# A change to a kernel

A Trainium2 kernel in raw Bass. Each change is traced through the code before it is run; then its result is given, and at the end why.

## The inputs

From the reference program:

~~~python
D_MODEL = 1024
BATCH = 1
SEQ = 1024
DEPTH = 1
DEC_BATCH = 8
DEC_SEQ = 1
PAST_LEN = 512
PAGE_SIZE = 128
D_MIX = D_MODEL
D_GROUP = D_MIX // 4
HEAD_DIM = D_GROUP // 4
H_FOX = D_GROUP // HEAD_DIM
H_NSA = D_GROUP // HEAD_DIM
G_NSA = 2
H_MEM = D_GROUP // HEAD_DIM
D_FOX = H_FOX * HEAD_DIM
D_NSA = H_NSA * HEAD_DIM
D_POOL = D_GROUP
D_MEMX = H_MEM * HEAD_DIM
KV_NSA = G_NSA * HEAD_DIM
POOL_WINDOWS = (2, 4, 8, 16)
N_POOL_GROUPS = len(POOL_WINDOWS)
POOL_GW = D_POOL // N_POOL_GROUPS
POOL_BUF = max(POOL_WINDOWS) - 1
N_MEM = 256
NSA_BLOCK = 64
NSA_TOPN = 16
NSA_WINDOW = 512
NSA_CMP_HID = 256
Q_BLOCK = 128
FGT_BIAS_MEAN = 3.0
RMS_EPS = 1e-6
NEG_INF = -1e30
FORCE_SCORE = 1e4
D_IN = 3 * D_FOX + H_FOX + D_NSA + 6 * KV_NSA + 3 * H_NSA + D_POOL + D_MEMX + D_MIX
kernel_name = "hymba_fox_nsa_pool_decoder_step"
F32 = jnp.float32
_drawn_inputs = setup_inputs
def setup_inputs(seed: int = 0) -> dict:
    key = jax.random.key(seed)
    k = jax.random.split(key, 24)
    n_pages = PAST_LEN // PAGE_SIZE
    n_used = DEC_BATCH * n_pages
    n_phys = n_used + max(1, n_used // 4)
    w_buf = min(NSA_WINDOW, PAST_LEN)
    def nrm(kk, shape, s=1.0):
        return s * jax.random.normal(kk, shape, F32)
    return {
        "x_prompt": nrm(k[0], (BATCH, SEQ, D_MODEL)),
        "x_sample": nrm(k[1], (DEC_BATCH, DEC_SEQ, D_MODEL)),
        "cache_fox_kv": nrm(k[2], (DEPTH, n_phys, PAGE_SIZE, 2, H_FOX, HEAD_DIM)),
        "cache_fox_lf": jax.nn.log_sigmoid(FGT_BIAS_MEAN + nrm(k[3], (DEPTH, n_phys, PAGE_SIZE, H_FOX))),
        "cache_nsa_kv": nrm(k[4], (DEPTH, n_phys, PAGE_SIZE, 4, G_NSA, HEAD_DIM)),
        "state_nsa_win": nrm(k[5], (DEPTH, DEC_BATCH, w_buf, 2, G_NSA, HEAD_DIM)),
        "state_pool": nrm(k[6], (DEPTH, DEC_BATCH, POOL_BUF, D_POOL)),
        "cache_mem_kv": nrm(k[7], (DEPTH, DEC_BATCH, N_MEM, 2, H_MEM, HEAD_DIM)),
        "page_table": jax.random.permutation(k[8], n_phys)[:n_used].reshape(DEC_BATCH, n_pages).astype(jnp.int32),
        "mem_prompt": nrm(k[9], (BATCH, N_MEM, D_MODEL)),
        "norm_g": 1.0 + nrm(k[10], (DEPTH, D_MODEL), 0.05),
        "w_in": nrm(k[11], (DEPTH, D_MODEL, D_IN), D_MODEL ** -0.5),
        "b_fgt": FGT_BIAS_MEAN + nrm(k[12], (DEPTH, H_FOX), 0.5),
        "nsa_pe": nrm(k[13], (DEPTH, 2, NSA_BLOCK, HEAD_DIM), 0.1),
        "nsa_w1": nrm(k[14], (DEPTH, 2, NSA_BLOCK * HEAD_DIM, NSA_CMP_HID), (NSA_BLOCK * HEAD_DIM) ** -0.5),
        "nsa_w2": nrm(k[15], (DEPTH, 2, NSA_CMP_HID, HEAD_DIM), (NSA_CMP_HID / 2.0) ** -0.5),
        "pool_w": nrm(k[16], (DEPTH, N_POOL_GROUPS, POOL_GW, POOL_GW), POOL_GW ** -0.5),
        "pool_scale": 1.0 + nrm(k[17], (DEPTH, D_POOL), 0.1),
        "w_mem_kv": nrm(k[18], (DEPTH, D_MODEL, 2 * D_MEMX), D_MODEL ** -0.5),
        "w_out": nrm(k[19], (DEPTH, D_MIX, D_MODEL), D_MIX ** -0.5),
        "final_g": 1.0 + nrm(k[20], (D_MODEL,), 0.05),
    }
def setup_inputs(seed=0):
    import zlib
    import numpy as np
    out = dict(_drawn_inputs(seed))
    spreads = {}
    factors = {'cache_fox_lf': 4.847, 'nsa_pe': 4.883}
    for name, (base, spread) in spreads.items():
        noise = np.random.default_rng([zlib.crc32(name.encode()), seed]).standard_normal(out[name].shape)
        drawn = base * np.exp(spread * noise) if base else spread * noise
        out[name] = jnp.asarray(drawn.astype(out[name].dtype))
    for name, factor in factors.items():
        out[name] = (out[name] * factor).astype(out[name].dtype)
    return out
~~~

## The kernel

This version passes the check below. Parts that the changes do not touch are left out, as marked.

~~~python
from contextlib import ExitStack
import concourse.bass as bass
from concourse import mybir
F32 = mybir.dt.float32
F32R = mybir.dt.float32r
BF16 = mybir.dt.bfloat16
I32 = mybir.dt.int32
ALU = mybir.AluOpType
ACT = mybir.ActivationFunctionType
AX = mybir.AxisListType
P = 128
D = 1024
# ... lines 13 to 15 left out
TT = T + NB
NQ = T // P
H = 4
DH = 64
# ... lines 20 to 22 left out
PAST = 512
NPG = PAST // P
NMEM = 256
# ... lines 26 to 37 left out
TILES = [("memk", 0, 0), ("memk", 1, 128), ("memv", 0, 256), ("memv", 1, 384),
# ... lines 39 to 45 left out
TILES += [("z", j, C_Z + 128 * j) for j in range(8)]
NT = len(TILES)
AT = {(w, j): m for m, (w, j, _) in enumerate(TILES)}
DVE_TAKES = [sum(1 for w, _, _ in TILES[:m] if w not in ("z", "gate")) for m in range(NT + 1)]
VSI = {("foxv", 0): 0, ("foxv", 1): 1, ("kc", 0): 2, ("vc", 0): 3, ("vs", 0): 4, ("vw", 0): 5,
       ("pool", 0): 6, ("pool", 1): 7}
KNI = {"foxk": 0, "ks": 4, "kw": 6}
QNI = {"foxq": 0, "nsaq": 4, "memq": 8}
# ... lines 54 to 60 stand in the diff
           for h in range(H) for i in order[i2:i2 + 2]]
    both = [u for a, b in zip(sel, win) for u in (a, b)]
    return mem, fox, both
MEM_U, FOX_U, NSA_U = attention_units()
UNITS = MEM_U + FOX_U + NSA_U
G0 = [0]
for _u in UNITS:
    G0.append(G0[-1] + (_u[4] + 3) // 4)
# ... lines 69 to 81 left out
         ("project", 21), ("pool_last", 0), ("project", 22), ("pool_last", 1), ("project", 23),
         ("pool_map", 0), ("project", 24), ("project", 25), ("pool_map", 1), ("sample_new", 0), ("sample_keys", 0),
         ("sample_values", 0), ("mix", 0)]
PHASE = [(0, len(MEM_U)), (len(MEM_U), len(MEM_U) + len(FOX_U)), (len(MEM_U) + len(FOX_U), len(UNITS))]
ZK = AT["z", 3]
KEY_JOBS = [[range(10 * i + a, 10 * i + b) for a, b in ((0, 4), (4, 7), (7, 10))] for i in range(4)]
def ahead(u):
    return 4 if UNITS[u][0] == "mem" else 2
# ... lines 90 to 96 stand in the diff
    return g // 2
def build(nc, x_p, x_s, c_fox, c_lf, c_nsa, st_win, st_pool, c_mem, ptab, mem_p, norm_g, w_in, b_f, pe_, w1,
          w2, pool_w, pool_s, w_mem, w_out, fin_g,
          y_p, y_s, o_foxkv, o_lf, o_nsakv, o_nsawin, o_pool, o_memkv, o_foxkv_s, o_lf_s, o_nsakv_s, o_win_s,
          o_pool_s):
    with ExitStack() as ctx:
        def sb(name, shape, dt=F32):
            return ctx.enter_context(nc.sbuf_tensor(name, shape, dt))
# ... lines 105 to 112 left out
        AUG = sb("AUG", [P, 8, TT])
        XT = sb("XT", [P, TT])
        NAT = sb("NAT", [P, NQ * 512])
        VW = sb("VW", [P, NQ * P])
        KW = sb("KW", [P, 4 * P])
        PP = sb("PP", [P, 4 * 1024])
        OB = sb("OB", [P, 4096 + NJ * (R_ALL + 1)])
        ident = sb("ident", [P, P])
        identb = sb("identb", [P, P], BF16)
        m_diag = sb("m_diag", [P, P], BF16)
        m_win = sb("m_win", [P, P], BF16)
        m_cmp = sb("m_cmp", [P, NQ, NCB], BF16)
        seen0 = sb("seen0", [P, NCB])
# ... lines 126 to 132 stand in the diff
        QNs, KNs = QKN[0:DH], QKN[DH:P, 0:8]
        VS = sb("VS", [P, 8, NB])
        KCa = sb("KCa", [DH + 2, 2, NCB])
        KCs = sb("KCs", [P, NB * SCB])
        VCP = sb("VCP", [96, 2 * P])
        VCs = VCP[0:NB * SCB, 0:P]
        pes = VCP[64:96, :].rearrange("p (k c) -> p k c", k=2)
# ... lines 140 to 150 left out
        XC = cs
# ... lines 152 to 160 left out
        mth, mtl = hh[:, :, T - NMEM:T], hl[:, :, T - NMEM:T]
        TH = WH[:, :, :, :].rearrange("p s k c -> p (s k c)")
        TL = WL[:, :, :, :].rearrange("p s k c -> p (s k c)")
        nat = NAT[:, :].rearrange("p (t c) -> p t c", t=NQ)
        vw = VW[:, :].rearrange("p (t c) -> p t c", t=NQ)
        kw = KW[:, :].rearrange("p (t c) -> p t c", t=4)
        o_nat = OB[:, 0:8192].rearrange("p (g t c) -> p g t c", g=4, t=NQ)
# ... lines 168 to 171 left out
        def pair_slot(q):
            if q < 16:
                where = PP[:, q * 256:(q + 1) * 256]
# ... lines 175 to 179 left out
        w1s = PP[:, :].rearrange("p (s j e) -> p s j e", s=2, j=8)
        HS = KW[:, 0:2 * R_ALL].rearrange("p (a r) -> p a r", a=2)
        PS = ctx.enter_context(nc.psum_tensor("PS", [P, 8, 512], F32))
        def bk(i):
            return PS[:, i, :]
        def flat(b0, blocks):
            if blocks <= 4:
                return bk(b0)[:, 0:blocks * P]
            return PS[:, b0:b0 + 2, :].rearrange("p a c -> p (a c)")[:, 0:blocks * P]
# ... lines 189 to 197 left out
        def nat_place(what, j):
            return {"memk": (nat, P * j), "memv": (nat, 256 + P * j), "foxk": (nat, P * j),
                    "foxv": (nat, 256 + P * j), "kc": (nat, 0), "vc": (nat, P), "ks": (nat, 256),
                    "vs": (nat, 384), "kw": (kw, 0), "vw": (vw, 0)}[what]
# ... lines 202 to 234 left out
        s_S = sem("s_S")
        s_nm = sem("s_nm")
        s_P = sem("s_P")
        s_pT = sem("s_pT")
        s_cD = sem("s_cD")
        s_cA = sem("s_cA")
        s_pv = sem("s_pv")
        s_on = sem("s_on")
# ... lines 243 to 245 left out
        s_v = sem("s_v")
        s_a = sem("s_a")
# ... lines 248 to 291 left out
        ring = PP[:, :].rearrange("p (s c) -> p s c", s=4)
# ... lines 293 to 311 left out
        X = OB[:, OT0:OT0 + PAST + 1]
        poolp = OB[0:15, OT0 + 520:OT0 + 776]
        PSUMS = OB[0:NB, OT0 + 776:OT0 + 1032]
        STP = [PP[0:NB, 3152:3216], PP[0:NB, 3216:3408], PP[0:NB, 3408:3856], NAT[0:NB, 3096:4056]]
        POOLD = NAT[:, 0:2048].rearrange("p (j t) -> p j t", j=2)
        v_ring = [XT[:, 0:1024], PP[:, 2048:2560], PP[:, 2560:3072], PP[:, 3072:3584]]
        XW = WR[:, :, :, :].rearrange("p s k c -> p s (k c)")
        def wo_raw(j):
            if j % 4 < 2:
                return WR[:, (NT + j) % 2, :, :]
            return PP[:, (j % 2) * 1024:(j % 2 + 1) * 1024].rearrange("p (k c) -> p k c", k=KC)
# ... lines 323 to 325 left out
        def _(pe):
            mm, tr = nc.tensor.matmul, nc.tensor.transpose
            nA, nD = [0], [0]
            def job_a():
# ... lines 330 to 332 left out
                return bk(6)
            def job_d():
# ... lines 335 to 337 left out
                return bk(7)
# ... lines 339 to 341 left out
            def item(i):
# ... lines 343 to 351 left out
                for k in range(KC):
                    last = tr(bk(2 * (i % 2) + k // 4)[:, (k % 4) * P:(k % 4) * P + rows],
                              src[:, k * P:(k + 1) * P], ident[0:rows, 0:rows])
                last.then_inc(s_itT, 1)
            def passes(out, lhs, rhs, k, between=None):
                mm(out, lhs[0], rhs[0], start=(k == 0), stop=False)
                if between:
                    next(between, None)
                mm(out, lhs[0], rhs[1], start=False, stop=False)
                if between:
                    next(between, None)
                return mm(out, lhs[1], rhs[0], start=False, stop=(k == KC - 1))
            def project(m):
# ... lines 365 to 370 left out
                if what in ("memk", "memv"):
                    for k in range(KC):
                        last = passes(bk(4 + s)[:, 0:NMEM], (WH[:, s, k, :], WL[:, s, k, :]),
                                      (mth[:, k, :], mtl[:, k, :]), k)
                else:
                    for c in range(3):
                        for k in range(KC):
                            t = slice(c * CH, (c + 1) * CH)
                            last = passes(bk(3 * s + c)[:, 0:CH], (WH[:, s, k, :], WL[:, s, k, :]),
                                          (hh[:, k, t], hl[:, k, t]), k)
                last.then_inc(s_proj, 1)
            def project_chunk(m, c):
# ... lines 383 to 387 left out
                for k in range(KC):
                    last = passes(bk(1 + c)[:, 0:CH], (WH[:, s, k, :], WL[:, s, k, :]), (hh[:, k, t], hl[:, k, t]), k)
# ... lines 390 to 393 left out
            def natural(m):
# ... lines 395 to 398 left out
                for side, tiles in enumerate(halves):
                    out = job_a() if side == 0 else job_d()
                    for n, t in enumerate(tiles):
                        if what in ("memk", "foxk", "ks", "kw"):
                            slot = 4 + {"memk": 2 * TILES[m][1], "foxk": 2 * TILES[m][1], "ks": 0, "kw": 2}[what]
                            for a in range(2):
                                last = tr(out[:, n * P + a * DH:n * P + a * DH + DH],
                                          AUG[0:DH, slot + a, t * P:(t + 1) * P], ident[0:DH, 0:DH])
                        else:
                            last = tr(out[:, n * P:(n + 1) * P], XT[:, t * P:(t + 1) * P], ident[:, :])
# ... lines 409 to 422 stand in the diff
                    n = min(4, nk - c)
                    inside = [b for b in masks if c <= b < c + n]
                    last = mm(bk(s0 + c // 4)[:, 0:n * P], AUG[0:rows, h, i * P:(i + 1) * P],
                              AUG[0:rows, slot, (k0 + c) * P:(k0 + c + n) * P], start=True, stop=not inside)
                    for b in inside:
                        last = mm(bk(s0 + c // 4)[:, (b - c) * P:(b - c + 1) * P], identb[:, :], masks[b][:, :],
                                  start=False, stop=(b == inside[-1]))
                last.then_inc(s_S, 1)
            def transpose_p(u):
                nk = UNITS[u][4]
                pe.wait_ge(s_P, u + 1)
                for c in range(0, nk, 4):
# ... lines 435 to 437 left out
                    for b in range(c, min(c + 4, nk)):
                        last = tr(bk(4 + g % 2)[:, (b - c) * P:(b - c + 1) * P],
                                  PP[:, prob_slot(u) + b * P:prob_slot(u) + (b + 1) * P], ident[:, :])
                    last.then_inc(s_pT, 1)
            def weigh_v(u):
                what, h, i, k0, nk = UNITS[u]
                if even(G0[u + 1]):
                    pe.wait_ge(s_cD, even(G0[u + 1]))
                if odd(G0[u + 1]):
                    pe.wait_ge(s_cA, odd(G0[u + 1]))
# ... lines 448 to 456 stand in the diff
                              PP[:, 2048 + prob_slot(u) + b * P:2048 + prob_slot(u) + (b + 1) * P], v,
                              start=(b == 0), stop=(b == nk - 1))
                last.then_inc(s_pv, 1)
            def attend(u0, u1):
                pe.wait_ge(s_fA, nA[0])
                pe.wait_ge(s_fD, nD[0])
                n = ahead(u0)
# ... lines 464 to 472 left out
                pe.wait_ge(s_on, u1)
# ... lines 474 to 487 left out
            def compress(kind):
# ... lines 489 to 493 left out
                for c in range(4):
                    n = 4 * kind + c
                    pe.wait_ge(s_w1[n % 2], 16 * (n // 2 + 1))
                    for jj in range(8):
                        j = 8 * c + jj
                        for e in range(2):
                            last = mm(bk(3 + e)[:, 0:R_ALL + 1], w1s[:, n % 2, jj, e * P:(e + 1) * P], FT[:, j, :],
                                      start=(j == 0), stop=(j == NJ - 1))
                    last.then_inc(s_w1u, 1)
            def compress_out(kind):
                pe.wait_ge(s_hs, kind + 1)
                if kind == 0:
                    out = job_a()
                    for a in range(2):
                        mm(out[0:DH, 0:R_PROMPT], W2[:, 0, a, :], HS[:, a, 0:R_PROMPT], start=(a == 0), stop=(a == 1))
                    for g in range(2):
                        c0 = R_PROMPT + g * NB * SCB
                        for a in range(2):
                            last = mm(out[g * DH:(g + 1) * DH, 64:64 + NB * SCB], W2[:, 0, a, :],
                                      HS[:, a, c0:c0 + NB * SCB], start=(a == 0), stop=(a == 1))
                    last.then_inc(s_TA, 1)
                else:
                    out = job_d()
                    for h in range(H):
                        g = h // 2
                        for a in range(2):
                            mm(out[32 * h:32 * h + NCB, h * DH:(h + 1) * DH], HS[:, a, g * NCB:(g + 1) * NCB],
                               W2[:, 1, a, :], start=(a == 0), stop=(a == 1))
                    for g in range(2):
                        c0 = R_PROMPT + g * NB * SCB
                        for a in range(2):
                            last = mm(out[0:NB * SCB, 256 + g * DH:256 + (g + 1) * DH], HS[:, a, c0:c0 + NB * SCB],
# ... lines 526 to 541 left out
            def cmp_scores():
# ... lines 543 to 546 left out
                for i in range(NQ):
                    for h in range(H):
                        last = mm(out[:, (4 * i + h) * NCB:(4 * i + h + 1) * NCB],
                                  AUG[0:DH + 2, h, i * P:(i + 1) * P], KCa[:, h // 2, :], start=True, stop=True)
                last.then_inc(s_TD, 1)
            def cmp_turn():
                pe.wait_ge(s_cm, 1)
                for half in range(2):
                    out = job_a() if half == 0 else job_d()
                    for t in range(4 * half, 4 * half + 4):
                        last = tr(out[:, (t % 4) * P:(t % 4 + 1) * P], PP[:, 1024 + t * P:1024 + (t + 1) * P], ident[:, :])
                    last.then_inc(s_TA if half == 0 else s_TD, 1)
            def cmp_out():
                jobs_taken()
                for q in range(4):
                    out = job_a() if q % 2 == 0 else job_d()
                    for a in range(2):
                        i = 2 * q + a
                        last = mm(out[:, a * 256:(a + 1) * 256], PP[:, 2048 + i * P:2048 + (i + 1) * P],
                                  PP[:, 3072:3072 + 256], start=True, stop=True)
                    last.then_inc(s_TA if q % 2 == 0 else s_TD, 1)
            def pool_last(j):
                taken(21 + j)
                out = job_d()
                tr(out[0:15, 0:P], PP[:, j * 1056 + T:j * 1056 + T + 15], ident[:, :]).then_inc(s_TD, 1)
            def pool_map(j):
                pe.wait_ge(s_pd, j + 1)
                for half in range(2):
                    for a in range(2):
                        out = job_a() if a == 0 else job_d()
                        for n in range(4):
                            t = 4 * half + n
                            last = mm(out[:, n * DH:(n + 1) * DH], POOLD[a * DH:(a + 1) * DH, j, t * P:(t + 1) * P],
# ... lines 580 to 704 left out
            def mix():
# ... lines 706 to 711 left out
                for t in range(NQ + 1):
# ... lines 713 to 719 left out
                    for half in range(2):
                        for k in range(KC):
                            sl = slice(s * 1024 + k * P, s * 1024 + (k + 1) * P)
                            c = slice(half * 512, (half + 1) * 512)
                            last = passes(bk(2 * s + half), (TH[:, sl], TL[:, sl]), (woh[:, k, c], wol[:, k, c]), k,
                                          samples)
                    last.then_inc(s_y, 1)
            for step, n in STEPS:
# ... lines 728 to 741 left out
                elif step == "attend":
# ... lines 743 to 749 left out
                    else:
                        taken(20)
                        attend(len(MEM_U) + len(FOX_U), len(UNITS))
# ... lines 753 to 779 left out
        def _(act):
            act1 = nc.scalar.activation
            nA, own = [0], [0]
            def link(ins):
                own[0] += 1
                ins.then_inc(s_a, 1)
                act.wait_ge(s_a, own[0])
            def job():
                nA[0] += 1
                act.wait_ge(s_TA, nA[0])
                return bk(6)
            def done(ins):
                ins.then_inc(s_fA, 1)
            def copy(out, in_, scale=None):
                if scale is None:
                    return act1(out, in_, ACT.Copy)
                return act1(out, in_, ACT.Copy, scale=scale)
            def square(i):
# ... lines 798 to 802 left out
                act1(NAT[0:rows, 3072:4096], xr[0:rows, i % 4, :], ACT.Square, accum_out=rms[0:rows, j:j + 1]).then_inc(s_sq, 1)
                act.wait_ge(s_sq, j + 1)
                act1(rms[0:rows, 16 + j:17 + j], rms[0:rows, j:j + 1], ACT.Sqrt, bias=epsc[0:rows, :],
                     scale=1.0 / D).then_inc(s_std, 1)
            def hi(i):
# ... lines 808 to 810 left out
                dst = mth[:, :, i * P:(i + 1) * P] if i < 2 else hh[:, :, (i - 2) * P:(i - 2) * P + rows]
                copy(dst, src).then_inc(s_hi, 1)
            def take(m):
# ... lines 814 to 822 left out
                elif what == "z":
                    act1(cut(AUG[:, j, :]), PS[:, 3 * s:3 * s + 3, 0:CH], ACT.Silu).then_inc(s_eva, 1)
                elif what == "memk":
                    copy(AUG[0:DH, 4 + 2 * j, 0:NMEM], bk(4 + s)[0:DH, 0:NMEM]).then_inc(s_eva, 1)
                elif what == "memv":
# ... lines 828 to 830 left out
                    copy(XT[0:DH, 0:NMEM], bk(4 + s)[0:DH, 0:NMEM]).then_inc(s_eva, 1)
                elif what in QNI:
                    copy(QNs[:, QNI[what] + 2 * j, :], news, SCALE)
                    copy(cut(AUG[0:DH, 2 * j, :]), src, SCALE).then_inc(s_eva, 1)
                elif what in KNI:
                    slot = {"foxk": 4 + 2 * j, "ks": 4, "kw": 6}[what]
                    copy(KNs[:, KNI[what] + 2 * j, :], news)
                    copy(cut(AUG[0:DH, slot, :]), src).then_inc(s_eva, 1)
                else:
                    copy(VS[0:DH, VSI[what, j], :], news)
                    if what == "pool":
                        copy(cut(PP[0:DH, j * 1056 + 15:j * 1056 + 15 + TT]), src).then_inc(s_eva, 1)
# ... lines 843 to 845 left out
            def take_chunk(m, c):
# ... lines 847 to 850 left out
                act1(AUG[:, TILES[m][1], c * CH:(c + 1) * CH], bk(1 + c)[:, 0:CH],
                     ACT.Silu).then_inc(s_eva if c == 2 else s_zt, 1)
            def natural(m):
# ... lines 854 to 856 left out
                n = {"memk": 1, "memv": 1, "kw": 2}.get(what, 4)
                dst, c = nat_place(what, j)
                copy(dst[:, 0:n, c:c + P], out[:, 0:n * P].rearrange("p (t c) -> p t c", c=P)).then_inc(s_fA, 1)
            def attend(u0, u1):
                n = ahead(u0)
                for u in range(u0, u1 + n - 1):
                    if u < u1:
                        act.wait_ge(s_nm, u + 1)
# ... lines 865 to 872 stand in the diff
                            if g % 2:
                                act.wait_ge(s_pT, g + 1)
                                if v >= n:
                                    act.wait_ge(s_pv, v - n + 1)
                                c = 4 * (g - G0[v])
                                blocks = min(4, UNITS[v][4] - c)
                                o = 2048 + prob_slot(v) + c * P
                                copy(PP[:, o:o + blocks * P], bk(5)[:, 0:blocks * P]).then_inc(s_cA, 1)
            def const(dst, src):
                act.dma_start(dst, src).then_inc(s_cst, 16)
# ... lines 883 to 890 left out
            for step, n in STEPS:
# ... lines 892 to 906 left out
                elif step == "gates":
                    act.wait_ge(s_fgv, 1)
                    act1(fga[:, :, 0:H], fga[:, :, 0:H], ACT.Exp, scale=-1.0)
                    act1(fga[:, :, H:16], FG[:, :, H:16], ACT.Exp, scale=-1.0).then_inc(s_fga, 1)
                    act.wait_ge(s_fga, 1)
                    act1(fga[:, :, 0:H], fga[:, :, 0:H], ACT.Ln, bias=1.0).then_inc(s_fga, 1)
                elif step == "compress":
# ... lines 914 to 920 left out
                    for a in range(2):
                        link(copy(peb[:, a:a + 1], bk(3 + a)[:, R_ALL:R_ALL + 1]))
                    for a in range(2):
                        last = act1(HS[:, a, :], bk(3 + a)[:, 0:R_ALL], ACT.Silu, bias=peb[:, a:a + 1])
# ... lines 925 to 929 left out
                elif step == "cmp_scores":
                    act.wait_ge(s_cmv, 1)
                    act1(PP[:, 0:512], PP[:, 0:512], ACT.Exp).then_inc(s_cma, 1)
                elif step == "cmp_turn":
                    out = job()
                    done(copy(PP[:, 2048:2560], out))
                elif step == "cmp_out":
                    for q in (0, 2):
                        out = job()
                        done(copy(o_nat[:, 2, 2 * q:2 * q + 2, :], out.rearrange("p (t c) -> p t c", t=2)))
                elif step == "pool_map":
                    for half in range(2):
                        out = job()
                        done(copy(o_nat[:, 3, 4 * half:4 * half + 4, n * P:n * P + DH],
# ... lines 944 to 950 left out
                elif step == "sample_keys":
                    act.wait_ge(s_qz, 1)
                    q = 0
                    for i in range(4):
                        for c in range(3):
                            take_chunk(ZK + i, c)
                            for n in KEY_JOBS[i][c]:
                                if n % 5 not in (0, 2, 4):
                                    continue
# ... lines 960 to 964 left out
                elif step == "sample_values":
                    take_chunk(NT - 1, 0)
                    act.wait_ge(s_sx, 1)
                    act1(X[:, :], X[:, :], ACT.Exp, bias=XC[:, 0:1], accum_out=XC[:, 1:2])
                    act1(XC[0:32, 8:16], XC[0:32, 8:16], ACT.Exp, bias=XC[0:32, 4:5],
                         accum_out=XC[0:32, 5:6]).then_inc(s_se, 1)
# ... lines 971 to 979 left out
                elif step == "mix":
# ... lines 981 to 989 left out
                    for t in range(NQ + 1):
# ... lines 991 to 995 left out
                        act1(XW[0:rows, s, :], PP[0:rows, s * 1024:(s + 1) * 1024], ACT.Square,
                             accum_out=rms[0:rows, t:t + 1]).then_inc(s_sq, 1)
                        act.wait_ge(s_sq, NQ + 2 + t)
                        act1(rms[0:rows, 16 + t:17 + t], rms[0:rows, t:t + 1], ACT.Sqrt, bias=epsc[0:rows, :],
# ... lines 1000 to 1002 left out
        def _(dve):
            v = nc.vector
            nD, own = [0], [0]
            def link(ins):
                own[0] += 1
                ins.then_inc(s_v, 1)
                dve.wait_ge(s_v, own[0])
            def job():
                nD[0] += 1
                dve.wait_ge(s_TD, nD[0])
                return bk(7)
            def done(ins):
                ins.then_inc(s_fD, 1)
            def normalise(i):
# ... lines 1017 to 1024 left out
                link(v.reciprocal(rms[0:rows, 16 + j:17 + j], rms[0:rows, 16 + j:17 + j]))
                v.scalar_tensor_tensor(out=xn[0:rows, j % 2, :], in0=xr[0:rows, i % 4, :],
                                       scalar=rms[0:rows, 16 + j:17 + j], in1=gbc[0:rows, :],
                                       op0=ALU.mult, op1=ALU.mult).then_inc(s_xn, 1)
# ... lines 1029 to 1038 left out
            def take(m):
# ... lines 1040 to 1047 left out
                if what == "memk":
                    last = v.tensor_copy(AUG[0:DH, 5 + 2 * j, 0:NMEM], bk(4 + s)[DH:P, 0:NMEM])
                elif what == "memv":
# ... lines 1051 to 1053 left out
                    last = v.tensor_copy(XT[DH:P, 0:NMEM], bk(4 + s)[DH:P, 0:NMEM])
                elif what in QNI:
                    v.tensor_scalar(QNs[:, QNI[what] + 2 * j + 1, :], news, SCALE, None, ALU.mult)
                    last = v.tensor_scalar(cut(AUG[0:DH, 2 * j + 1, :]), src, SCALE, None, ALU.mult)
                elif what in KNI:
                    slot = {"foxk": 5 + 2 * j, "ks": 5, "kw": 7}[what]
                    v.tensor_copy(KNs[:, KNI[what] + 2 * j + 1, :], news)
                    last = v.tensor_copy(cut(AUG[0:DH, slot, :]), src)
                else:
                    v.tensor_copy(VS[DH:P, VSI[what, j], :], news)
                    if what == "pool":
                        if j == 0:
                            v.memset(PP[:, 0:15], 0.0)
                            v.memset(PP[:, 1056:1071], 0.0)
                        last = v.tensor_copy(cut(PP[DH:P, j * 1056 + 15:j * 1056 + 15 + TT]), src)
# ... lines 1069 to 1071 left out
                last.then_inc(s_evd, 1)
            def natural(m):
                what, j, _ = TILES[m]
                out = job()
                nat_free(dve, m)
                n = {"memk": 1, "memv": 1, "kw": 2}.get(what, 4)
                dst, c = nat_place(what, j)
                done(v.tensor_copy(dst[:, n:2 * n, c:c + P], out[:, 0:n * P].rearrange("p (t c) -> p t c", c=P)))
# ... lines 1080 to 1095 stand in the diff
                    link(v.tensor_tensor(c, r, fga[:, i, g:g + 1], ALU.mult))
                    v.scalar_tensor_tensor(out=dst, in0=src, scalar=c, in1=dst, op0=ALU.mult,
                                           op1=ALU.add).then_inc(s_on, 1)
            def attend(u0, u1):
                n = ahead(u0)
                for u in range(u0, u0 + n):
                    negmax(u)
                for u in range(u0, u1):
                    for g in range(G0[u], G0[u + 1]):
                        if g % 2 == 0:
# ... lines 1106 to 1109 left out
                            blocks = min(4, UNITS[u][4] - c)
                            o = 2048 + prob_slot(u) + c * P
                            v.tensor_copy(PP[:, o:o + blocks * P], bk(4)[:, 0:blocks * P]).then_inc(s_cD, 1)
# ... lines 1113 to 1117 left out
            def pool_mean(j):
                dve.wait_ge(s_eva, 22 + j)
                dve.wait_ge(s_nst, 80)
                U = PP[:, j * 1056:j * 1056 + 15 + T]
                A, B = NAT[:, 2048:2048 + 15 + T], PP[:, 2112:2112 + 15 + T]
# ... lines 1123 to 1134 left out
                for a, S_, w in parts:
                    r = slice(a * DH, (a + 1) * DH)
                    v.scalar_tensor_tensor(out=POOLD[r, j, 16:T], in0=S_[r, 31:n], scalar=1.0 / w, in1=U[r, 31:n],
                                           op0=ALU.mult, op1=ALU.subtract)
                    link(v.tensor_tensor(POOLD[r, j, 0:16], S_[r, 15:31], rcnt[r, j, :], ALU.mult))
                    last = v.tensor_tensor(POOLD[r, j, 0:16], POOLD[r, j, 0:16], U[r, 15:31], ALU.subtract)
                last.then_inc(s_pd, 1)
            for step, n in STEPS:
# ... lines 1143 to 1159 left out
                elif step == "gates":
                    dve.wait_ge(s_pc, 2)
                    dve.wait_ge(s_cst, 96)
                    link(v.tensor_tensor(slope_row, slope_row, ident[:, :], ALU.mult))
                    link(v.tensor_reduce(SLC[:, :], slope_row, AX.X, ALU.add))
                    link(v.tensor_scalar(BC[:, :], BC[:, :], SLC[:, 0:1], None, ALU.mult))
# ... lines 1166 to 1168 left out
                    link(v.reciprocal(rcnt[:, :, :], rcnt[:, :, :]))
                    link(v.tensor_tensor(PLW[:, :, :], PLW[:, :, :], PLS[:, :, :], ALU.mult))
# ... lines 1171 to 1175 left out
                    link(v.tensor_tensor(lf[:, :, :], FG[:, :, 0:H],
                                         bfb[:, :].unsqueeze(1).to_broadcast([P, NQ + 1, H]), ALU.add))
                    v.scalar_tensor_tensor(out=fga[:, :, 0:H], in0=lf[:, :, :], scalar=-1.0, in1=lf[:, :, :],
                                           op0=ALU.mult, op1=ALU.max).then_inc(s_fgv, 1)
# ... lines 1180 to 1183 left out
                    v.reciprocal(fga[:, :, H:16], fga[:, :, H:16]).then_inc(s_gate, 1)
                    dve.wait_ge(s_gate, 1)
                elif step == "forget":
                    for half in range(2):
                        out = job()
                        ini = 0.0 if half == 0 else OB[0:H, 511:512]
                        v.tensor_tensor_scan(OB[0:H, half * 512:(half + 1) * 512], onesc[0:H, 0:1].to_broadcast([H, 512]),
                                             out[0:H, :], ini, ALU.mult, ALU.add).then_inc(s_fD, 1)
                        dve.wait_ge(s_fD, nD[0])
                    v.tensor_scalar(OB[0:H, 1024:2048], OB[0:H, 0:1024], -1.0, None, ALU.mult).then_inc(s_c, 1)
                elif step == "compress":
# ... lines 1195 to 1201 left out
                    if n == 1:
                        out = job()
                        link(v.memset(PP[:, 3072:3328], 0.0))
                        for h in range(H):
                            r = slice(32 * h, 32 * h + NCB)
                            v.tensor_copy(PP[r, 3072 + h * DH:3072 + (h + 1) * DH], out[r, h * DH:(h + 1) * DH])
                        done(v.tensor_copy(VCs[:, :], out[0:NB * SCB, 256:384]))
                elif step == "cmp_scores":
                    out = job()
                    E = PP[:, 0:512].rearrange("p (i h n) -> p i h n", i=NQ, h=H)
                    E3 = PP[:, 0:512].rearrange("p (q n) -> p q n", n=NCB)
                    v.tensor_tensor(E, out.rearrange("p (i h n) -> p i h n", i=NQ, h=H),
                                    m_cmp[:, :, :].unsqueeze(2).to_broadcast([P, NQ, H, NCB]), ALU.add).then_inc(s_fD, 1)
                    dve.wait_ge(s_fD, nD[0])
                    link(v.tensor_reduce(cs[:, 0:32], E3, AX.X, ALU.max))
                    v.tensor_tensor(E3, E3, cs[:, 0:32].unsqueeze(2).to_broadcast([P, 32, NCB]),
                                    ALU.subtract).then_inc(s_cmv, 1)
                    dve.wait_ge(s_cma, 1)
                    link(v.tensor_tensor(E3[:, 0:H, :], E3[:, 0:H, :], seen0[:, :].unsqueeze(1).to_broadcast([P, H, NCB]),
                                         ALU.mult))
                    link(v.tensor_reduce(cs[:, 32:64], E3, AX.X, ALU.add))
                    link(v.tensor_scalar(cs[:, 32:64], cs[:, 32:64], 1e-30, None, ALU.max))
                    link(v.reciprocal(cs[:, 32:64], cs[:, 32:64]))
                    link(v.tensor_tensor(cs[:, 64:96].rearrange("p (i h) -> p i h", i=NQ),
                                         cs[:, 32:64].rearrange("p (i h) -> p i h", i=NQ),
                                         fga[:, 0:NQ, H:16:3], ALU.mult))
                    link(v.memset(PP[:, 1024:2048], 0.0))
                    v.tensor_tensor(PP[:, 1024:2048].rearrange("p (q n) -> p q n", n=32)[:, :, 0:NCB], E3,
                                    cs[:, 64:96].unsqueeze(2).to_broadcast([P, 32, NCB]), ALU.mult).then_inc(s_cm, 1)
                elif step == "cmp_turn":
                    out = job()
                    done(v.tensor_copy(PP[:, 2560:3072], out))
# ... lines 1234 to 1300 left out
                elif step == "sample_values":
# ... lines 1302 to 1308 left out
                    v.tensor_reduce(XC[0:32, 4:5], XC[0:32, 8:16], AX.X, ALU.max, negate=True).then_inc(s_sx, 1)
# ... lines 1310 to 1317 left out
                    v.tensor_tensor(XC[0:32, 16:80].rearrange("p (b n) -> p b n", b=NB),
                                    E8[0:32, :].unsqueeze(2).to_broadcast([32, NB, SCB]),
                                    XC[0:32, 8:16].unsqueeze(1).to_broadcast([32, NB, SCB]), ALU.mult).then_inc(s_px, 1)
# ... lines 1321 to 1330 left out
                elif step == "mix":
# ... lines 1332 to 1341 left out
                    def gate(t):
# ... lines 1343 to 1347 left out
                        if t == NQ:
                            sample_outputs()
                            v.tensor_tensor(gg, oTs[:, :, :], sz, ALU.mult).then_inc(s_g, 1)
                        else:
                            dve.wait_ge(s_oT, t + 1)
                            src = PS[:, 4:6, :].rearrange("p a (k c) -> p (a k) c", k=4)
                            v.tensor_tensor(gg, src, sz, ALU.mult).then_inc(s_g, 1)
# ... lines 1355 to 1360 left out
                    def final(t):
# ... lines 1362 to 1367 left out
                        v.scalar_tensor_tensor(out=y1, in0=y1, scalar=rms[0:rows, 16 + t:17 + t], in1=gf[0:rows, :],
                                               op0=ALU.mult, op1=ALU.mult).then_inc(s_yo, 1)
# ... lines 1370 to 1387 left out
        def _(pool):
            g = nc.gpsimd
            own = [0]
            def link(ins):
                own[0] += 1
                ins.then_inc(s_pb, 1)
                pool.wait_ge(s_pb, own[0])
# ... lines 1395 to 1400 left out
            def split(s, landed, hi_, lo_, count):
                pool.wait_ge(s_w[s], landed)
                g.tensor_tensor(hi_, WR[:, s, :, :], ones, ALU.mult).then_inc(s_wcp, 1)
# ... lines 1404 to 1463 left out
        def _(sp):
            xp, xs = x_p[0], x_s[:, 0, :]
            win, wout = w_in[0], w_out[0]
# ... lines 1467 to 1474 left out
            def load_w(m):
                if m >= 2:
                    sp.wait_ge(s_split, m - 1)
                if m == AT["gate", 0]:
                    for dst, c, sem_ in ((slice(0, H), C_F, s_w[m % 2]), (slice(H, 16), C_G, s_wg)):
                        sp.dma_start(WR[:, m % 2, :, dst],
                                     win[:, c:c + dst.stop - dst.start].rearrange("(k p) c -> p k c", p=P)).then_inc(sem_, 16)
# ... lines 1482 to 1487 left out
            def load_pair(q):
                kind, n, half = q // 16, (q % 16) // 2, q % 2
                if q == 0:
                    sp.wait_ge(s_on, PHASE[0][1])
# ... lines 1492 to 1496 left out
                for a in range(2):
                    pg = page(NPG * n + 2 * half + a)
                    for g in range(2):
                        src = c_nsa[0, bass.ds(pg, 1), :, kind, g, :].rearrange("o (j r) d -> (o j) r d", r=2)
                        dst = pair_slot(q)[a * DH:(a + 1) * DH, g, :].rearrange("p (r d) -> p r d", r=2)
                        sp.dma_start(dst, src).then_inc(s_pair[n], 16)
# ... lines 1503 to 1508 left out
            def store_nat(dst, what):
                sp.dma_start(dst, what).then_inc(s_nst, 16)
# ... lines 1511 to 1539 left out
            sp.dma_start(AUG[65:66, 0:4, 0:T], OB[0:H, 0:1024]).then_inc(s_aug, 16)
            sp.dma_start(AUG[64:65, 4:8, 0:T], OB[0:H, 1024:2048]).then_inc(s_aug, 16)
# ... lines 1542 to 1552 left out
            sp.wait_ge(s_on, PHASE[1][1])
            sp.dma_start(AUG[64:66, :, :], AUG[96:98, :, :]).then_inc(s_aug, 16)
# ... lines 1555 to 1583 left out
            sp.wait_ge(s_on, len(UNITS))
# ... lines 1585 to 1599 left out
            def load_kv(b, br, kv, pn, slots):
                if br in (0, 1):
                    for pg in range(NPG):
                        if br == 0:
                            dst = slots[0][:, pg * 256:(pg + 1) * 256]
                            src = c_fox[0, bass.ds(pn[pg], 1), :, kv, :, :].rearrange("o t h d -> (o t) (h d)")
                        else:
                            dst = slots[1][:, pg * P:(pg + 1) * P]
                            src = c_nsa[0, bass.ds(pn[pg], 1), :, 2 + kv, :, :].rearrange("o t g d -> (o t) (g d)")
                        sp.dma_start(dst, src).then_inc(s_kv[br], 16)
# ... lines 1610 to 1626 left out
            for dst, c in ((GC[32:64, 0:1], 1), (GC[64:96, 0:1], 2), (GC[0:32, 1:2], 0)):
                sp.dma_start(dst, fga[0:NB, NQ, H + c:16:3]).then_inc(s_sd, 16)
# ... lines 1629 to 1697 left out
            for t in range(NQ + 1):
# ... lines 1699 to 1702 left out
                sp.dma_start(y_s[:, 0, :] if t == NQ else y_p[0, t * P:(t + 1) * P, :],
                             PP[0:rows, (t % 2) * 1024:(t % 2 + 1) * 1024]).then_inc(s_yst[t % 2], 16)
# ... lines 1705 to 1731 left out
~~~

## The check

Each version is built for the chip and then run in the instruction-level simulator with its race detector on. The run must end, and the outputs must be finite and agree with the reference within bounds. A version can fail by a data race, a semaphore race, a deadlock, NaN or inf, wrong values, a read of memory that it has not written, or a refusal by the build. The simulator fills memory that was never written with NaN and refuses most reads of bytes that still belong to an earlier tile.

## Change 1, to the kernel above

~~~diff
--- before.py
+++ after.py
@@ -54,7 +54,7 @@
 O_SLOT = [0, 2, 3, 1]
 def attention_units():
     order = [7, 0, 6, 1, 5, 2, 4, 3]
-    mem = [("mem", h, i, 0, NMEM // P) for i in range(NQ) for h in range(H)]
+    mem = [("mem", hp, i, 0, 2 * NMEM // P) for i in range(NQ) for hp in range(H // 2)]
     fox = [("fox", h, i, 0, i + 1) for i in order for h in range(H)]
     sel = [("sel", h, i, 0, i + 1) for i2 in range(0, NQ, 2) for h in range(H) for i in order[i2:i2 + 2]]
     win = [("win", h, i, max(0, i - WIN_T), min(i, WIN_T) + 1) for i2 in range(0, NQ, 2)
@@ -90,7 +90,7 @@
 def score_bank(u):
     return u % 4 if ahead(u) == 4 else 2 * (u % 2)
 def prob_slot(u):
-    return u % 4 * 256 if ahead(u) == 4 else u % 2 * 1024
+    return u % 4 * 512 if ahead(u) == 4 else u % 2 * 1024
 def even(g):
     return (g + 1) // 2
 def odd(g):
@@ -126,7 +126,7 @@
         lf = sb("lf", [P, NQ + 1, H])
         fga = sb("fga", [P, NQ + 1, 16])
         bfb = sb("bfb", [P, H])
-        stat = sb("stat", [P, 32])
+        stat = sb("stat", [P, 64])
         rms = sb("rms", [P, 32])
         epsc = sb("epsc", [P, 1])
         QKN = sb("QKN", [P, 12, NB])
@@ -409,14 +409,18 @@
                     last.then_inc(s_TA if side == 0 else s_TD, 1)
             def scores(u):
                 what, h, i, k0, nk = UNITS[u]
-                rows = DH if what == "mem" else DH + 2
-                slot = {"mem": 4 + h, "fox": 4 + h, "sel": 4 + h // 2, "win": 6 + h // 2}[what]
+                rows = DH + 2
+                slot = {"mem": None, "fox": 4 + h, "sel": 4 + h // 2, "win": 6 + h // 2}[what]
                 if u >= ahead(u):
                     pe.wait_ge(s_P, u - ahead(u) + 1)
                 s0 = score_bank(u)
-                masks = {}
-                if what != "mem":
-                    masks[nk - 1] = m_diag
+                if what == "mem":
+                    for e in range(2):
+                        last = mm(bk(s0)[:, e * NMEM:(e + 1) * NMEM], AUG[0:DH, 2 * h + e, i * P:(i + 1) * P],
+                                  AUG[0:DH, 4 + 2 * h + e, 0:NMEM], start=True, stop=True)
+                    last.then_inc(s_S, 1)
+                    return
+                masks = {nk - 1: m_diag}
                 if what == "win" and i >= WIN_T:
                     masks[0] = m_win
                 for c in range(0, nk, 4):
@@ -448,9 +452,15 @@
                 if u >= 2:
                     pe.wait_ge(s_on, u - 1)
                 for b in range(nk):
+                    if what == "mem":
+                        e, t = b // 2, b % 2
+                        last = mm(bk(6 + u % 2)[:, e * DH:(e + 1) * DH],
+                                  PP[:, 2048 + prob_slot(u) + b * P:2048 + prob_slot(u) + (b + 1) * P],
+                                  nat[:, t, 256 + (2 * h + e) * DH:256 + (2 * h + e + 1) * DH],
+                                  start=(t == 0), stop=(t == 1))
+                        continue
                     t = k0 + b
-                    v = {"mem": nat[:, t, 256 + h * DH:256 + (h + 1) * DH],
-                         "fox": nat[:, t, 256 + h * DH:256 + (h + 1) * DH],
+                    v = {"fox": nat[:, t, 256 + h * DH:256 + (h + 1) * DH],
                          "sel": nat[:, t, 384 + (h // 2) * DH:384 + (h // 2 + 1) * DH],
                          "win": vw[:, t, (h // 2) * DH:(h // 2 + 1) * DH]}[what]
                     last = mm(bk(6 + u % 2)[:, 0:DH],
@@ -865,8 +875,16 @@
                         if u >= n:
                             act.wait_ge(s_pT, G0[u - n + 1])
                         c, nk, k = prob_slot(u), UNITS[u][4], u % 8
-                        act1(PP[:, c:c + nk * P], flat(score_bank(u), nk), ACT.Exp, bias=stat[:, k:k + 1],
-                             accum_out=stat[:, 8 + k:9 + k]).then_inc(s_P, 1)
+                        if UNITS[u][0] == "mem":
+                            for e in range(2):
+                                k = 2 * (u % 8) + e
+                                last = act1(PP[:, c + e * NMEM:c + (e + 1) * NMEM],
+                                            bk(score_bank(u))[:, e * NMEM:(e + 1) * NMEM], ACT.Exp,
+                                            bias=stat[:, k:k + 1], accum_out=stat[:, 16 + k:17 + k])
+                            last.then_inc(s_P, 1)
+                        else:
+                            act1(PP[:, c:c + nk * P], flat(score_bank(u), nk), ACT.Exp, bias=stat[:, k:k + 1],
+                                 accum_out=stat[:, 16 + k:17 + k]).then_inc(s_P, 1)
                     v = u - n + 1
                     if v >= u0:
                         for g in range(G0[v], G0[v + 1]):
@@ -1080,16 +1098,29 @@
             def negmax(u):
                 nk = UNITS[u][4]
                 dve.wait_ge(s_S, u + 1)
+                if UNITS[u][0] == "mem":
+                    k = 2 * (u % 8)
+                    v.tensor_reduce(stat[:, k:k + 2], bk(score_bank(u)).rearrange("p (e c) -> p e c", e=2), AX.X,
+                                    ALU.max, negate=True).then_inc(s_nm, 1)
+                    return
                 v.tensor_reduce(stat[:, u % 8:u % 8 + 1], flat(score_bank(u), nk), AX.X, ALU.max,
                                 negate=True).then_inc(s_nm, 1)
             def norm(u):
                 what, h, i, _, _ = UNITS[u]
                 dve.wait_ge(s_pv, u + 1)
-                dst = o_nat[:, {"mem": 1, "fox": 0, "sel": 2, "win": 2}[what], i, h * DH:(h + 1) * DH]
+                if what == "mem":
+                    k = 2 * (u % 8)
+                    r = stat[:, 32 + k:34 + k]
+                    link(v.reciprocal(r, stat[:, 16 + k:18 + k]))
+                    v.tensor_tensor(o_nat[:, 1, i, h * P:(h + 1) * P].rearrange("p (e d) -> p e d", e=2),
+                                    bk(6 + u % 2)[:, 0:P].rearrange("p (e d) -> p e d", e=2),
+                                    r.unsqueeze(2).to_broadcast([P, 2, DH]), ALU.mult).then_inc(s_on, 1)
+                    return
+                dst = o_nat[:, {"fox": 0, "sel": 2, "win": 2}[what], i, h * DH:(h + 1) * DH]
                 src = bk(6 + u % 2)[:, 0:DH]
-                r, c = stat[:, 16 + u % 8:17 + u % 8], stat[:, 24 + u % 8:25 + u % 8]
-                link(v.reciprocal(r, stat[:, 8 + u % 8:9 + u % 8]))
-                if what in ("mem", "fox"):
+                r, c = stat[:, 32 + u % 8:33 + u % 8], stat[:, 48 + u % 8:49 + u % 8]
+                link(v.reciprocal(r, stat[:, 16 + u % 8:17 + u % 8]))
+                if what == "fox":
                     v.tensor_scalar(dst, src, r, None, ALU.mult).then_inc(s_on, 1)
                 else:
                     g = H + 3 * h + (1 if what == "sel" else 2)
~~~

### Trace

1. Hunks in order.
 - `attention_units`: mem units become head pairs `(hp, i, 0, 4)`, 16 units instead of 32, with nk 4 instead of 2.
 - `prob_slot`: mem stride 512 instead of 256, over PP.
 - `stat`: 64 columns instead of 32.
 - `scores`: a mem branch with two matmuls into one bank and one `s_S`.
 - `weigh_v`: a mem branch with four matmuls into columns 0:128 of bank 6 or 7.
 - ACT `attend`: two Exp instructions per mem unit, and sums moved to stat 16+.
 - `negmax` and `norm`: mem branches on two columns; r moves to 32+, c to 48+.

2. Unit and group numbering. `G0` adds `(4 + 3) // 4 = 1` for a mem unit, as it did for nk 2. So G0[u] = u for u ≤ 16, and fox begins at u = 16, g = 16. Both are even, as 32 and 32 were, so the parities of `u % 2` and `g % 2` in fox and NSA do not move. Do the waits follow? The printed ones use `PHASE`, `len(MEM_U)`, `len(UNITS)`, `G0`, `u0` and `u1`: `sp.wait_ge(s_on, PHASE[0][1])` now asks for 16, and 16 norms increment `s_on`. Each mem unit still gives one `s_S`, `s_nm`, `s_P`, `s_pT`, `s_pv` and `s_on`. Whether a left-out line names 32 cannot be seen.

3. Score operands. For u = 0, h = 0 and i = 0: e = 0 uses AUG slots 0 and 4, e = 1 slots 1 and 5. For u = 15, h = 1 and i = 7: slots 2, 3 and 6, 7. The writers are `take`: memq j puts heads 2j and 2j+1 in slots 2j and 2j+1; memk j puts them in 4+2j and 5+2j, columns 0:NMEM. So slot 2h+e and slot 4+2h+e belong to one head. Contraction is 64 rows on both sides. The outputs are columns 0:256 and 256:512 of bank u % 4, exactly 2 KiB.

4. Does the second `start=True` in one bank spoil the first half? The PSUM page of the Trainium skill says that `first_mm` clears the bits of the whole bank, not its data. The first matmul is already a complete group (`stop=True`), and nothing adds to it later. Its data stays.

5. Score bank reuse. u = 4 writes bank 0 after `s_P >= 1`, which is incremented by the second Exp of unit 0. The first Exp is earlier on ScalarE's strict FIFO, so the bank's last reader is finished. At the border u = 16 writes banks 0 and 1 after `s_P >= 15`, covering units 12 and 13; u = 17 writes 2 and 3 after 16, covering 14 and 15. DVE's reads precede Exp through `s_nm`.

6. `negmax`: input is a bank viewed `[P, 2, 256]`, output `stat[:, k:k+2]`, k = 2*(u % 8), reduced on X. It is one PSUM input with an fp32 SBUF output, which is legal. The two maxima match e = 0 and e = 1. ACT reads column `2 * (u % 8) + e` as bias after `s_nm >= u+1`, so both columns have been written.

7. Columns of stat. Maxima fill 0..15, sums 16..31, r 32..47 (last slice 46:48), and c 48..55; all are inside 64. Fox uses 0..7, 16..23, 32..39, 48..55. Reuse: unit 8 returns to unit 0's columns. Score 8 waits for `s_P >= 5`, and ACT is in order, so the bias of unit 0 is read. The sum of unit 0 is read by norm(0); ACT's Exp(8) waits for negmax(8). The DVE loop order at 1113 to 1117 is left out, but the period is still eight units, with four ahead. At the border, fox 16 uses columns 0 and 16, last used by mem unit 8. The prologue negmax(16) stands in the fox `attend`, and the PE ended the mem phase with `pe.wait_ge(s_on, u1)`, so norms 0..15 precede score 16. No overlap remains there.

8. Two accumulating Exps back to back: do the sums mix? Each has its own `accum_out` column, and `sample_values` issues two in succession with separate outputs. That resemblance is no proof, but the tables page describes the accumulator output as the sum along that instruction's free dim. Column 16+k is written once per instruction.

9. PP extents. Probabilities occupy slots 0, 512, 1024, 1536, each 512 wide, ending at 2048. Transposed ones lie at 2048 + the same, ending at 4096 = PP's width. ACT writes `c + e*256` for 256 columns, and PE transposes b = 0..3 at `prob_slot + b*P`, so b = 2, 3 are e = 1. Four blocks fill bank 4 or 5. The copies use `blocks = min(4, 4) = 4`, 512 columns to `2048 + prob_slot`. They agree.

10. Reuse of PP. Exp(4) waits for `s_pT >= G0[1] = 1`, so unit 0's transposes are done. Copy of v = 5 on ACT waits for `s_pv >= 2`; unit 1's value matmuls are finished. DVE's copy wait is in 1106 to 1109, left out and not touched. At the border Exp(16) writes 0:1024, formerly units 12 and 13, after `s_pT >= G0[15] = 15`; Exp(17) writes 1024:2048, units 14 and 15, after 16. The copies go by `s_pv` 15 and 16. The wider mem slots are covered.

11. The new ground: PP 1024:2048 and 3072:4096 are now used in the mem phase. Who else holds them then? `ring` views PP as four slots of 1024 columns. If `xr` is that ring, its readers include ACT square and DVE normalise. All prompt rows must be normalised before memq is projected, hence before score 0; the chain `s_S`, `s_nm` puts those reads before Exp(0). Pairs in PP begin only after `s_on >= PHASE[0][1]`. `STP` in 3152:3856 pairs with NAT 3096:4056, which foxk and foxv fill, and its widths 64, 192, 448, 960 fit the pool windows, so a late use is probable. The w1 loads and `slope_row`'s place are left out; a transfer there during mem is not shown.

12. Values. `nat[:, t, 256 + (2h+e)*64 : ...]` with t = b % 2: memv j sits at 256 + 128j, tiles 0 and 1, so the head is 2h+e. Output columns e*64 of bank 6 + u%2; start at t = 0, stop at t = 1, with e = 0 complete before e = 1 starts. So only one group is open at a time. `s_on >= u-1` frees the bank from unit u-2.

13. Does `weigh_v` see all copies? u = 0: even(1) = 1, odd(1) = 0; u = 1: 1 and 1; u = 15: 8 and 8. Even groups go to DVE, odd to ACT: eight each. It closes.

14. `norm`: reciprocal of `stat[:, 16+k:18+k]` into 32+k:34+k, linked by `s_v`, so the DVE read-after-write has its semaphore. Then a `[P,2,64]` multiply, one PSUM input and one broadcast SBUF input, into `o_nat[:, 1, i, h*128:(h+1)*128]`. Head 2h+e lands at (2h+e)*64, as before. Fox and NSA branches keep their formulas with moved columns, r at 32 and c at 48 matching ACT's 16+k sums.

15. Space grows by 128 bytes per partition; the total cannot be formed.

16. Weighing: no printed line gives a fault. The riskiest new access is ACT's and DVE's writes into PP 1024:2048 and 3072:4096 during the mem phase; toward the next users it is closed by `sp.wait_ge(s_on, PHASE[0][1])` and by `s_pT >= G0[u - n + 1]`. If it fails, a race with an unseen load into that part of PP is likeliest. The forecast is a pass.

Verdict before the run: it passes the check (chance of passing: 83 in 100).

### Result

The version passed the check.

## Why change 1 passed

A near version failed with a data race:

~~~text
RaceCondition: Single-core race (core 0)
READ(stat) without proper synchronization with prior op WRITE(stat) which is Activation instruction #58, but this READ is only synchronized with Activation instructions through #53.
Prior Instruction I-6124 : ACT Activation wait:S[s_pT]>=1 out=[dt.float32@PP_set:[[4096, 128], [1, 256]], dt.float32@stat_set+8:[[32, 128], [1, 1]]] in=[dt.float32@PS_set:[[4096, 128], [1, 256]], dt.float32@stat_set:[[32, 128], [1, 1]], 1, 0] func=ActivationFunctionType.Exp  update:S[s_a]++1
Current Instruction I-7157 : DVE Reciprocal wait:S[s_pv]>=1 out=[dt.float32@stat_set+16:[[32, 128], [1, 2]]] in=[dt.float32@stat_set+8:[[32, 128], [1, 2]]]  update:S[s_v]++1
~~~

From that version to this one (the hunks that bear on the fault; one other is left out):

~~~diff
--- before.py
+++ after.py
@@ -127,5 +127,5 @@
         fga = sb("fga", [P, NQ + 1, 16])
         bfb = sb("bfb", [P, H])
-        stat = sb("stat", [P, 32])
+        stat = sb("stat", [P, 64])
         rms = sb("rms", [P, 32])
         epsc = sb("epsc", [P, 1])
@@ -878,14 +878,12 @@
                         if UNITS[u][0] == "mem":
                             for e in range(2):
-                                k = 2 * (u % 4) + e
+                                k = 2 * (u % 8) + e
                                 last = act1(PP[:, c + e * NMEM:c + (e + 1) * NMEM],
                                             bk(score_bank(u))[:, e * NMEM:(e + 1) * NMEM], ACT.Exp,
-                                            bias=stat[:, k:k + 1], accum_out=stat[:, 8 + k:9 + k])
-                                if e == 0:
-                                    link(last)
+                                            bias=stat[:, k:k + 1], accum_out=stat[:, 16 + k:17 + k])
                             last.then_inc(s_P, 1)
                         else:
                             act1(PP[:, c:c + nk * P], flat(score_bank(u), nk), ACT.Exp, bias=stat[:, k:k + 1],
-                                 accum_out=stat[:, 8 + k:9 + k]).then_inc(s_P, 1)
+                                 accum_out=stat[:, 16 + k:17 + k]).then_inc(s_P, 1)
                     v = u - n + 1
                     if v >= u0:
@@ -1102,5 +1100,5 @@
                 dve.wait_ge(s_S, u + 1)
                 if UNITS[u][0] == "mem":
-                    k = 2 * (u % 4)
+                    k = 2 * (u % 8)
                     v.tensor_reduce(stat[:, k:k + 2], bk(score_bank(u)).rearrange("p (e c) -> p e c", e=2), AX.X,
                                     ALU.max, negate=True).then_inc(s_nm, 1)
@@ -1112,7 +1110,7 @@
                 dve.wait_ge(s_pv, u + 1)
                 if what == "mem":
-                    k = 2 * (u % 4)
-                    r = stat[:, 16 + k:18 + k]
-                    link(v.reciprocal(r, stat[:, 8 + k:10 + k]))
+                    k = 2 * (u % 8)
+                    r = stat[:, 32 + k:34 + k]
+                    link(v.reciprocal(r, stat[:, 16 + k:18 + k]))
                     v.tensor_tensor(o_nat[:, 1, i, h * P:(h + 1) * P].rearrange("p (e d) -> p e d", e=2),
                                     bk(6 + u % 2)[:, 0:P].rearrange("p (e d) -> p e d", e=2),
~~~

The easiest place to break was `stat`. A mem unit now needs two maxima, two sums and two reciprocals, and `ahead(u)` lets the Exps run up to four units ahead of the norm.

The near version kept 32 columns and used `k = 2 * (u % 4) + e`, so units 0 and 4 shared a sum column. In its message the prior Exp waits for `s_pT>=1`. By `if u >= n: act.wait_ge(s_pT, G0[u - n + 1])` that is unit 4, k = 0, writing `stat+8`. The Reciprocal waits for `s_pv>=1`, so it is `norm(0)`, reading `stat+8` and `stat+9`. Nothing makes Exp(4) wait for `norm(0)`: `s_nm` orders it only after `negmax(4)`. The message has Exp(4) write before `norm(0)` reads, so the left-out DVE loop must issue `negmax(4)` before `norm(0)`.

In this version `k = 2 * (u % 8) + e`, with sums at `16 + k` and `stat` at 64 columns, gives each unit a pair that returns only at unit 8. Exp(8) waits for `negmax(8)`, which, if the loop keeps that order, DVE issues after `norm(0)`. The earlier passing kernel had the same period of eight through `u % 8`. The removed `link` made ScalarE wait for a unit's first Exp, not for DVE's `norm`, and was not the protection.

The deciding rule comes from the code and the message: where nothing else orders the last reader of a column before its next writer, the column's reuse distance must exceed the number of units ahead.

On a chip. No chip run of this version is shown, and a pass in the simulator leaves that open.

The trace in hindsight. The forecast was right. Step 7 decided it: eight units between uses of a `stat` column against four ahead, with Exp(8) behind `negmax(8)`. It rested on the DVE loop order, which is left out, and it did not show that `norm(0)` precedes `negmax(8)`. Step 16 named the PP slots as riskiest, while the near version broke in `stat`. Step 7 has one false detail that changes nothing: fox does not use columns 48..55, since only the branch for `sel` and `win` writes `c`. Step 11 rested on left-out lines and a guess about `ring` and `STP`; step 10 left the DVE copy wait unseen. The result settles, for the simulator, the unseen PP uses, the left-out waits and the SBUF space.

To carry over. When a change doubles the per-unit columns of a small statistics buffer in a pipelined loop, compare the new reuse period with the number of units ahead, and find what orders the last reader of a column before the next writer.
